# A change to a kernel

A Trainium2 kernel in raw Bass. Each change is traced through the code before it is run; then its result is given, and at the end why.

## The inputs

From the reference program:

~~~python
D_MODEL = 1024
BATCH = 1
SEQ = 256
DEPTH = 2
N_EVEN = (DEPTH + 1) // 2
N_ODD = DEPTH // 2
EPS = 1e-6
ROPE_THETA = 10000.0
Q_BLOCK = 128
GDN_HEADS = 4
GDN_DK = 128
GDN_DV = 128
GDN_CONV = 4
GDN_CHUNK = 64
GDN_QK = GDN_HEADS * GDN_DK
GDN_V = GDN_HEADS * GDN_DV
GDN_CONV_CH = 2 * GDN_QK + GDN_V
MOBA_HEADS = 4
MOBA_DH = 128
MOBA_BLOCK = 256
MOBA_TOPK = 3
MOBA_W = MOBA_HEADS * MOBA_DH
HY_SIZES = (GDN_CONV_CH, GDN_V, GDN_HEADS, GDN_HEADS, MOBA_W, MOBA_W, MOBA_W)
HY_IN = sum(HY_SIZES)
HY_SPLITS = tuple(int(i) for i in np.cumsum(HY_SIZES)[:-1])
HY_OUT = GDN_V + MOBA_W
MLA_HEADS = 8
MLA_Q_RANK = 512
MLA_KV_RANK = 256
MLA_NOPE = 128
MLA_ROPE = 64
MLA_V = 128
MLA_IN = MLA_Q_RANK + MLA_KV_RANK + MLA_ROPE
PEER_HEADS = 8
PEER_NKEYS = 128
PEER_EXPERTS = PEER_NKEYS * PEER_NKEYS
PEER_DKEY = 256
PEER_TOPK = 16
PEER_TOK_CHUNK = 128
GRID_W = 64
HEAD_DIM = 64
ATT_Q_HEADS = 8
ATT_KV_HEADS = 2
ATT_Q_W = ATT_Q_HEADS * HEAD_DIM
HY_WIDTH = 512
HY_ORDER = 2
def setup_inputs(seed=0):
    out = dict(first_inputs(seed))
    for name, value in second_inputs(seed + 1).items():
        if name != "x":
            out[name + "_2"] = value
    return out
def setup_inputs(seed=0):
    import zlib
    import numpy as np
    out = dict(_drawn_inputs(seed))
    spreads = {}
    factors = {'norm_mix': 4.912,
     'norm_ffn': 3.372,
     'gdn_o_norm': 6.533,
     'mla_q_norm': 8.0,
     'mla_kv_norm': 8.0,
     'ln_mix_2': 3.016,
     'attn_qnorm_2': 8.0,
     'attn_knorm_2': 8.0,
     'hy_b1_2': 5.589,
     'hy_b2_2': 4.136,
     'hy_b3_2': 3.303,
     'hy_freq_2': 8.0,
     'gla_b_lr_2': 2.879,
     'gla_onorm_2': 6.891,
     'ln_x_2': 8.0,
     'ln_mem_2': 8.0,
     'x_qnorm_2': 8.0,
     'x_knorm_2': 8.0,
     'ln_mlp_2': 3.728}
    for name, (base, spread) in spreads.items():
        noise = np.random.default_rng([zlib.crc32(name.encode()), seed]).standard_normal(out[name].shape)
        drawn = base * np.exp(spread * noise) if base else spread * noise
        out[name] = jnp.asarray(drawn.astype(out[name].dtype))
    for name, factor in factors.items():
        out[name] = (out[name] * factor).astype(out[name].dtype)
    return out
~~~

## The kernel

This version passes the check below. Parts that the changes do not touch are left out, as marked.

~~~python
from contextlib import ExitStack
import concourse.bass as bass
from concourse import mybir
import numpy as np
F32 = mybir.dt.float32
F32R = mybir.dt.float32r
I32 = mybir.dt.int32
U32 = mybir.dt.uint32
ALU = mybir.AluOpType
ACT = mybir.ActivationFunctionType
AX = mybir.AxisListType.X
P = 128
# ... lines 13 to 103 left out
def two_blocks(nc, a, upto=99):
    ctx = ExitStack()
    with ctx:
        S = Signals(nc, ctx)
# ... lines 108 to 163 left out
        TE, VE, SE, GE, SP = nc.tensor, nc.vector, nc.scalar, nc.gpsimd, nc.sync
# ... lines 165 to 186 left out
        before = {}
# ... lines 188 to 385 left out
        def pairs(m, lo=0, hi=None):
            hi = hi or m.shape[1]
            return [m[:, c:min(c + 2, hi), :] for c in range(lo, hi, 2)]
# ... lines 389 to 587 left out
        def plan_cols(name, w, lo, hi):
# ... lines 589 to 592 left out
            for n0 in range(lo, hi, per):
                n = min(per, hi - n0)
                plan(name, v[:, :, n0:n0 + n], kc, n)
        def plan_mod_early():
            v = a["mod_w"][0].rearrange("(c p) n -> p c n", p=P)
            for i in range(EARLY):
                for half in range(2):
                    plan("mod0", v[:, 4 * half:4 * half + 4, 512 * i:512 * i + 512], 4, 512)
                    after = {1: ones_sp, 5: x_sp}.get(2 * i + half)
                    if after:
                        before.setdefault(len(weights), []).append(after)
        def plan_hybrid():
            w = a["hy_w_in"][0]
            plan_cols("gdn_qk", w, 0, 256)
            before.setdefault(len(weights), []).append(inputs_sp)
            plan_cols("gdn_qk", w, 256, 512)
            plan_cols("gdn_qk", w, 512, 1024)
            plan("gdn_ba", w.rearrange("(c p) n -> p c n", p=P)[:, :, 2048:2056], DC, 8)
            plan_cols("gdn_v", w, 1024, 1536)
            plan_cols("gdn_z", w, 1536, 2048)
            plan_cols("moba_q", w, 2056, 2568)
            plan_cols("moba_k", w, 2568, 3080)
            plan_cols("moba_v", w, 3080, 3592)
            before.setdefault(len(weights), []).append(mod_sp)
            plan_cols("hy_out", a["hy_w_out"][0], 0, D)
        def plan_mla():
            plan_cols("mla_ckv", a["mla_w_in"][0], 512, 768)
            plan_cols("mla_cq", a["mla_w_in"][0], 0, 512)
            plan_cols("mla_kr", a["mla_kr"], 0, P)
            plan_cols("mla_kn", a["mla_ukn"], 0, 1024)
            plan_cols("mla_qr", a["mla_uqr"], 0, 512)
            plan_cols("mla_qn", a["mla_uqn"], 0, 512)
            plan_cols("mla_v", a["mla_uv"], 0, 1024)
            plan_cols("mla_qn", a["mla_uqn"], 512, 1024)
            plan_cols("mla_out", a["mla_w_out"][0], 0, D)
        def plan_peer(L):
            plan_cols("peer_q", a["peer_w_q"][L], 0, HP * P)
            plan("sub_keys", a["sub_keys"][L].rearrange("(c p) n -> p c n", p=P), HP, NKEY)
            before.setdefault(len(weights), []).append(lambda: peer_sp(L))
        def plan_second(L):
            w = a["w_in_2"][L]
            if L == 0:
                plan("hyena_net", None, 1, FT + 128, P, hyena_pieces(L))
                before.setdefault(len(weights), []).append(tables_sp)
            plan_cols("att_q", w, 0, 512)
            plan_cols("att_k", a["att_kdup"][L], 0, 256)
            plan_cols("att_v", w, 640, 768)
            plan_cols("hyena_in", w, 768, 2304)
            plan_cols("gla_qk", w, 2304, 2816)
            plan_cols("gla_v", w, 2816, 3328)
            plan_cols("gla_o", w, 3328, 3840)
            plan("gla_lr", None, DC, 64, P, decay_pieces(L))
            for i in range(3):
                if i == 2:
                    plan("mem", a["memT"].rearrange("(c p) n -> p c n", p=P), DC, T)
                plan_cols("gate", w, 3872 + i * D, 3872 + (i + 1) * D)
            for br in ("w_br_attn_2", "w_br_hyena_2", "w_br_gla_2"):
                plan_cols("branch", a[br][L], 0, D)
            plan_cols("x_k", a["x_wk_2"][L], 0, 512)
            plan_cols("mix_out", a["w_out_2"][L], 0, D)
            plan_cols("x_k", a["x_wk_2"][L], 512, D)
            plan_cols("x_v", a["x_wv_2"][L], 0, 512)
            plan_cols("x_q", a["x_wq_2"][L], 0, D)
            plan_cols("x_v", a["x_wv_2"][L], 512, D)
            if L < DEPTH - 1:
                before.setdefault(len(weights), []).append(windows_sp)
            plan_cols("x_o", a["x_wo_2"][L], 0, D)
            plan_cols("mlp1", a["mlp_w1_2"][L], 0, D_FF)
            plan_cols("mlp2", a["mlp_w2_2"][L], 0, 6 * P)
            if L < DEPTH - 1:
                plan("hyena_net", None, 1, FT + 128, P, hyena_pieces(L + 1))
            plan_cols("mlp2", a["mlp_w2_2"][L], 6 * P, D)
        DECAY = DC * 64
        def hyena_pieces(L):
            row = lambda v: v.rearrange("(a n) -> a n", a=1)
            return [(0, 64, 0, FT, a["hy_w3_2"][L]), (64, 1, 0, FT, row(a["hy_b3_2"][L])),
                    (0, 33, FT, 64, a["hy_w1_2"][L]), (0, 64, FT + 64, 64, a["hy_w2_2"][L])]
        def decay_pieces(L):
            row = lambda v: v.rearrange("(a n) -> a n", a=1)
            return [(0, P, 0, DC * 64, a["gla_lrdup"][L].rearrange("(c p) n -> p c n", p=P)),
                    (0, 16, DECAY, 256, a["gla_w_lr_2"][L, 0]), (16, 1, DECAY, 256, row(a["gla_b_lr_2"][L, 0])),
                    (32, 16, DECAY, 256, a["gla_w_lr_2"][L, 1]), (48, 1, DECAY, 256, row(a["gla_b_lr_2"][L, 1]))]
        condv = small[:, 8:16]
        mod_late_in = [big[:, SCR + 7216 + i * D:SCR + 7216 + (i + 1) * D] for i in range(2)]
        mod_late = [big[:, SCR + 9264 + i * D:SCR + 9264 + (i + 1) * D] for i in range(2)]
# ... lines 678 to 685 stand in the diff
                b = acquire("dve")
                for j in range(4):
                    m = mm(ps[:, b, j:j + 1], mod_total[i % 2][:, j * P:(j + 1) * P], C["ones"][:, 0:1],
                           start=True, stop=True)
                m.then_inc(S["tile_for_dve"], 1)
                frees(b, "mod_part")
        def mod_early_dve():
            def columns(i):
                c = slice(4 * i, 4 * i + 4)
                VE.tensor_tensor(modv[:, c], take("dve")[:, 0:4], V["mod_b"][:, c], ALU.add).then_inc(S["mod_part"], 1)
                VE.wait_ge(S["mod_part"], S.nth(VE, "mod_part"))
            for i in range(EARLY):
                for k in range(DC):
                    slot = 2 * i + k // 4
                    w = ring_slot(slot)[:, 0:RING_W // 2].rearrange("p (c n) -> p c n", c=4)[:, k % 4, :]
                    if k % 4 == 0:
                        VE.wait_ge(S[f"weights_in_{slot % RING}"], weights_in(slot))
                    signal = "mod_early" if k % 4 == 3 else "dve_step"
                    if k == 0:
                        VE.tensor_scalar(mod_total[i % 2], w, condv[:, k:k + 1], None, ALU.mult)\
                            .then_inc(S[signal], 1)
                    else:
                        VE.scalar_tensor_tensor(out=mod_total[i % 2], in0=w, scalar=condv[:, k:k + 1],
                            in1=mod_total[i % 2], op0=ALU.mult, op1=ALU.add).then_inc(S[signal], 1)
                    VE.wait_ge(S[signal], S.nth(VE, signal))
                if i >= 1:
                    columns(i - 1)
            columns(EARLY - 1)
            col = modv[:, 8:16]
            VE.scalar_tensor_tensor(out=col, in0=col, scalar=1.0, in1=V["norm_mix"][:, 0:8],
                op0=ALU.add, op1=ALU.mult).then_inc(S["dve_step"], 1)
            VE.wait_ge(S["dve_step"], S.nth(VE, "dve_step"))
        def mod_sp():
            mod = a["mod_w"][0].rearrange("(c p) n -> p c n", p=P)
            SP.wait_ge(S["roots_ready"], 2)
            for p in range(HMOD):
                if p >= 2:
                    SP.wait_ge(S["mod_sum"], p - 1)
                seg = 2 + p // DC
                SP.dma_start(mod_late_in[p % 2], mod[:, p % DC, seg * D:(seg + 1) * D])\
                    .then_inc(S[f"mod_in_{p % 2}"], 16)
        def mod_cols_pe(seg):
            TE.wait_ge(S["mod_sum"], DC * (seg + 1))
            b = acquire("act")
            for j in range(DC):
                m = mm(ps[:, b, j:j + 1], mod_late[seg % 2][:, j * P:(j + 1) * P], C["ones"][:, 0:1],
                       start=True, stop=True)
            m.then_inc(S["tile_for_act"], 1)
            frees(b, "mod_part")
        def mod_pieces_dve(lo, hi):
            for p in range(lo, hi):
                seg, c = p // DC, p % DC
                total, part = mod_late[seg % 2], mod_late_in[p % 2]
                VE.wait_ge(S[f"mod_in_{p % 2}"], 16 * (p // 2 + 1))
                if c == 0:
                    if seg >= 2:
                        VE.wait_ge(S["mod_part"], EARLY + seg - 1)
                    VE.tensor_scalar(total, part, condv[:, c:c + 1], None, ALU.mult).then_inc(S["mod_sum"], 1)
                else:
                    VE.scalar_tensor_tensor(out=total, in0=part, scalar=condv[:, c:c + 1], in1=total,
                        op0=ALU.mult, op1=ALU.add).then_inc(S["mod_sum"], 1)
                VE.wait_ge(S["mod_sum"], p + 1)
        def mod_cols_act(seg):
            c = 16 + DC * seg
            SE.activation(modv[:, c:c + DC], take("act")[:, 0:DC], ACT.Copy).then_inc(S["mod_part"], 1)
            SE.wait_ge(S["mod_part"], S.nth(SE, "mod_part"))
        def mod_dve(L, lo, hi):
            VE.wait_ge(S["mod_part"], EARLY + (hi - lo) // 2)
            m = modv[:, 48 * L:48 * L + 48]
            c = slice(4 * lo, 4 * hi)
            VE.tensor_tensor(m[:, c], m[:, c], V["mod_b"][:, 48 * L + 4 * lo:48 * L + 4 * hi],
                ALU.add).then_inc(S["dve_step"], 1)
            VE.wait_ge(S["dve_step"], S.nth(VE, "dve_step"))
            for which, norm in ((1, "norm_mix"), (4, "norm_ffn")):
                if 4 * lo <= 8 * which < 4 * hi:
                    col = m[:, 8 * which:8 * which + 8]
                    VE.scalar_tensor_tensor(out=col, in0=col, scalar=1.0, in1=V[norm][:, 8 * L:8 * L + 8],
                        op0=ALU.add, op1=ALU.mult).then_inc(S["dve_step"], 1)
                    VE.wait_ge(S["dve_step"], S.nth(VE, "dve_step"))
        def mod_from_sums_dve():
# ... lines 766 to 816 left out
        def rotate_pe(name, q, nchunk, rot, rows=P):
            TE.wait_ge(S[name], expected[name])
            for c0 in range(0, nchunk, 2):
                b = acquire("dve")
                for c in range(c0, min(c0 + 2, nchunk)):
                    m = mm(ps[:, b, (c - c0) * T:(c - c0 + 1) * T], rot, q[:, c, :], start=True, stop=True)
                m.then_inc(S["tile_for_dve"], 1)
                frees(b, "rotated")
        def rotate_dve(q, nchunk, cosv, sinv, tmp, name):
            for c0 in range(0, nchunk, 2):
                n = min(2, nchunk - c0)
                t = take("dve")[:, 0:n * T].rearrange("p (c n) -> p c n", n=T)
                bc = lambda v: v.unsqueeze(1).to_broadcast([P, n, T])
                VE.tensor_tensor(tmp[:, 0:n, :], t, bc(sinv), ALU.mult).then_inc(S["rotated"], 1)
                VE.wait_ge(S["rotated"], S.nth(VE, "rotated"))
                VE.tensor_tensor(q[:, c0:c0 + n, :], q[:, c0:c0 + n, :], bc(cosv), ALU.mult).then_inc(S["dve_step"],
                    1)
                VE.wait_ge(S["dve_step"], S.nth(VE, "dve_step"))
                signal = name if c0 + 2 >= nchunk else "dve_step"
                VE.tensor_tensor(q[:, c0:c0 + n, :], q[:, c0:c0 + n, :], tmp[:, 0:n, :], ALU.add).then_inc(S[signal],
                    1)
                VE.wait_ge(S[signal], S.nth(VE, signal))
        class Z:
            pass
        def hybrid_places():
            z = Z()
            at = lambda lo, n: big[:, SCR + lo:SCR + lo + n]
            parts = lambda v: v.rearrange("p (c n) -> p c n", n=T)
            z.pad = at(0, 12 * 260).rearrange("p (c n) -> p c n", n=260)
            z.conv = parts(at(3120, 3072))
            z.q, z.k, z.v = z.conv[:, 0:4, :], z.conv[:, 4:8, :], z.conv[:, 8:12, :]
            z.z, z.sq, z.rs = parts(at(6192, 1024)), parts(at(7216, 2048)), parts(at(9264, 2048))
            o = [11312]
            def small_place(n):
                o[0] += n
                return at(o[0] - n, n)
            by_tile = lambda n: small_place(2 * n).rearrange("p (m n) -> p m n", m=TM)
            z.ba, z.bb = by_tile(8), by_tile(8)
            z.g, z.beta, z.nbeta, z.ncum = by_tile(4), by_tile(4), by_tile(4), by_tile(4)
            z.al, z.cum, z.st = small_place(8), small_place(32), small_place(8)
            assert o[0] <= 11424
            z.ktm, z.kbeg, z.vb = (at(11424 + 1024 * k, 1024).rearrange("p (m h d) -> p m h d", m=TM, h=GH)
                                   for k in range(3))
            z.kdec = z.ktm
            z.dec, z.decT, z.R, z.N, z.NT = (at(14496 + 1024 * k, 1024).rearrange("p (g n) -> p g n", g=8)
                                             for k in range(5))
            z.wT = z.dec
            z.cos, z.sin, z.pos = (at(19616 + T * k, T) for k in range(3))
            assert 19616 + 3 * T <= SCR_N
            z.inv, z.qk, z.u = (uvr[:, 1024 * k:1024 * (k + 1)].rearrange("p (g n) -> p g n", g=8) for k in range(3))
            z.state, z.vnew = (uvr[:, 3072 + 512 * k:3584 + 512 * k].rearrange("p (h d) -> p h d", h=GH)
                               for k in range(2))
            z.o = parts(uvr[:, 4096:5120])
            z.t1, z.t2 = uvr[:, 5120:5376], uvr[:, 5376:5632]
            z.tmp = parts(uvr[:, 5632:6144])
            z.h_high = parts(uvr_r[:, 6144:8192])
            z.aq, z.ak = parts(at(0, 1024)), parts(at(1024, 1024))
            z.av = at(2048, 1024).rearrange("p (m n) -> p m n", m=TM)
            n_at = 14496 + 3 * 1024
            z.p = [parts(at(n_at + 512 * i, 512)) for i in range(2)]
            z.pt = [parts(at(n_at + 1024 + 512 * i, 512)) for i in range(2)]
            return z
        zh = hybrid_places()
        DK = 128
        lastdim = lambda v, n: v.unsqueeze(len(v.shape)).to_broadcast(list(v.shape) + [n])
        def hybrid_linears():
            x_high, x_low = zh.h_high, h_low
            yield from split_steps("gdn_qk", x_high, x_low, DC, 1024, "act", "qkv_out", first="x_split")
            yield from split_tm_steps("gdn_ba", x_high, x_low, 8, "dve", "ba_out")
            yield from split_steps("gdn_v", x_high, x_low, DC, 512, "act", "qkv_out")
            yield from split_steps("gdn_z", x_high, x_low, DC, 512, "act", "projections")
            yield from split_steps("moba_q", x_high, x_low, DC, 512, "act", "att_in")
            yield from split_steps("moba_k", x_high, x_low, DC, 512, "act", "att_in")
            yield from split_tm_steps("moba_v", x_high, x_low, 512, "act", "att_in")
        ROUNDS = 5
        MOD_PIECES = (5, 2, 5, 5, 0)
        MOD_BESIDE = (2, 2, 3)
        def hybrid_pe():
            z = zh
            run = hybrid_linears()
# ... lines 897 to 904 stand in the diff
            TE.wait_ge(S["gates_log"], S.nth(TE, "gates_log"))
            b = acquire("dve")
            for m_ in range(TM):
                mm(ps[:, b, 8 * m_:8 * m_ + 4], C["upto"], z.g[:, m_, :], start=True, stop=True)
                mm(ps[:, b, 8 * m_ + 4:8 * m_ + 8], C["later"], z.g[:, m_, :], start=True, stop=True)
            for c in range(NCH):
                r0 = GC * (c % 2)
                i = mm(ps[:, b, 16 + 4 * c:20 + 4 * c], C["blk"][:, r0:r0 + 1].to_broadcast([P, P]), z.g[:, c // 2, :],
                       start=True, stop=True)
            i.then_inc(S["tile_for_dve"], 1)
            frees(b, "gate_sums")
            TE.wait_ge(S["gate_masks"], S.nth(TE, "gate_masks"))
            for m_ in range(TM):
                b = acquire("dve")
                i = mm(ps[:, b, :], C["ones"], z.N[:, 4 * m_:4 * m_ + 4, :], start=True, stop=True)
                i.then_inc(S["tile_for_dve"], 1)
                frees(b, "gate_rows")
            linear()
            TE.wait_ge(S["qk_normed"], S.nth(TE, "qk_normed"))
            for src, pool, name in ((z.k, "act", "k_turned"), (z.v, "dve", "v_turned")):
                for m_ in range(TM):
                    b = acquire(pool)
                    for g in range(GH):
                        i = TE.transpose(ps[:, b, g * P:(g + 1) * P], src[:, g, m_ * P:(m_ + 1) * P], C["ident"])
                    i.then_inc(S[filled[pool]], 1)
                    frees(b, name)
            for lhs, rhs, name in ((z.k, z.k, "kk_out"), (z.k, z.q, "kq_out")):
                for m_ in range(TM):
                    b = acquire("dve")
                    tok = slice(m_ * P, (m_ + 1) * P)
                    for g in range(GH):
                        i = mm(ps[:, b, g * P:(g + 1) * P], lhs[:, g, tok], rhs[:, g, tok], start=True, stop=True)
                    i.then_inc(S["tile_for_dve"], 1)
                    frees(b, name)
            linear()
            TE.wait_ge(S["n_ready"], S.nth(TE, "n_ready"))
            for m_ in range(TM):
                b = acquire("act")
                for g in range(GH):
                    i = TE.transpose(ps[:, b, g * P:(g + 1) * P], z.N[:, 4 * m_ + g, :], C["ident"])
                i.then_inc(S["tile_for_act"], 1)
                frees(b, "powers")
            for r in range(ROUNDS):
                TE.wait_ge(S["powers"], expected["powers"])
                for lhs, rhs in ((z.NT, z.N),) + (((z.N, z.NT),) if r < ROUNDS - 1 else ()):
                    for m_ in range(TM):
                        b = acquire("act")
                        for g in range(4 * m_, 4 * m_ + 4):
                            i = mm(ps[:, b, (g % 4) * P:(g % 4 + 1) * P], lhs[:, g, :], rhs[:, g, :],
                                   start=True, stop=True)
                        i.then_inc(S["tile_for_act"], 1)
                        frees(b, "powers")
                squared = expected["powers"]
                if r == 3:
                    mod_cols_pe(0)
                linear()
                TE.wait_ge(S["powers"], squared)
                TE.wait_ge(S["inverse"], S.nth(TE, "inverse"))
                for m_ in range(TM):
                    b = acquire("dve")
                    for g in range(4 * m_, 4 * m_ + 4):
                        i = mm(ps[:, b, (g % 4) * P:(g % 4 + 1) * P], z.N[:, g, :], z.inv[:, g, :],
                               start=True, stop=True)
                    i.then_inc(S["tile_for_dve"], 1)
                    frees(b, "inverse_part")
            rotate_pe("att_in", z.aq, 4, C["rot128"])
            rotate_pe("att_in", z.ak, 4, C["rot128"])
            TE.wait_ge(S["inverse"], S.nth(TE, "inverse"))
            TE.wait_ge(S["k_scaled"], S.nth(TE, "k_scaled"))
            for m_ in range(TM):
                b = acquire("act")
                for g in range(GH):
                    i = mm(ps[:, b, g * P:(g + 1) * P], z.inv[:, 4 * m_ + g, :], z.vb[:, m_, g, :], start=True, stop=True)
                i.then_inc(S["tile_for_act"], 1)
                frees(b, "uw_out")
            for m_ in range(TM):
                b = acquire("act")
                for g in range(GH):
                    i = mm(ps[:, b, g * P:(g + 1) * P], z.kbeg[:, m_, g, :], z.inv[:, 4 * m_ + g, :],
                           start=True, stop=True)
# ... lines 985 to 1055 left out
        def hybrid_act():
# ... lines 1057 to 1062 left out
            SE.wait_ge(S["ones_in"], 16)
# ... lines 1064 to 1176 left out
        def hybrid_dve():
# ... lines 1178 to 1369 left out
            mod_dve(0, EARLY, 10)
# ... lines 1371 to 1375 left out
        def mla_places():
# ... lines 1377 to 1390 left out
            low = lambda lo, n: rest_r[:, lo * T:(lo + n) * T].rearrange("p (c n) -> p c n", n=T)
# ... lines 1392 to 1948 left out
        def ones_sp():
            SP.dma_start(consts[:, 0:2 * P], a["consts"][:, 0:2 * P]).then_inc(S["ones_in"], 16)
# ... lines 1951 to 1966 left out
        def second_places():
# ... lines 1968 to 1983 left out
            at = lambda lo, n: big[:, SCR + lo:SCR + lo + n]
# ... lines 1985 to 2021 left out
            split_at_ = lambda lo, n: rest_r[:, lo:lo + n].rearrange("p (c n) -> p c n", n=T)
# ... lines 2023 to 2440 left out
        def mixers_dve(L):
# ... lines 2442 to 2467 left out
            def conv_tap(j, lo, hi):
                for c in range(lo, hi):
# ... lines 2470 to 2475 left out
                VE.wait_ge(S["dve_step"], S.nth(VE, "dve_step", hi - lo))
# ... lines 2477 to 2952 left out
~~~

## The check

Each version is built for the chip and then run in the instruction-level simulator with its race detector on. The run must end, and the outputs must be finite and agree with the reference within bounds. A version can fail by a data race, a semaphore race, a deadlock, NaN or inf, wrong values, a read of memory that it has not written, or a refusal by the build. The simulator fills memory that was never written with NaN and refuses most reads of bytes that still belong to an earlier tile.

## Change 1, to the kernel above

~~~diff
--- before.py
+++ after.py
@@ -678,8 +678,8 @@
         HMOD = 3 * DC
         mod_total = [big[:, SCR + i * 512:SCR + (i + 1) * 512] for i in range(2)]
         EARLY = 4
-        def mod_early_pe():
-            for i in range(EARLY):
+        def mod_early_pe(lo, hi):
+            for i in range(lo, hi):
                 for half in range(2):
                     last_use(next_slot("mod0"), ("mod_early", 2 * i + half + 1))
                 TE.wait_ge(S["mod_early"], 2 * i + 2)
@@ -897,8 +897,10 @@
             def linear(n=1):
                 for _ in range(n):
                     next(run)
+            TE.wait_ge(S["ones_in"], 16)
+            mod_early_pe(0, 2)
             block_norm_pe(z.sq)
-            mod_early_pe()
+            mod_early_pe(2, EARLY)
             linear(7)
             TE.wait_ge(S["squares"], S.nth(TE, "squares", 3))
             norm_pe([[c] for c in range(8)], 8, C["ones"], z.sq)
~~~

### Trace

1. Hunk one turns `mod_early_pe()` into `mod_early_pe(lo, hi)`. The body is otherwise unchanged: `next_slot("mod0")`, `last_use`, the wait on `mod_early`, one `acquire("dve")` bank, four matmuls, `tile_for_dve`, `frees(b, "mod_part")`. Hunk two adds `TE.wait_ge(S["ones_in"], 16)`, runs i = 0, 1 before `block_norm_pe(z.sq)`, and runs i = 2, 3 after it. No shape, buffer or constant changes.

2. Are all four trips still made, with the right slots? `mod_early_pe(0, 2)` gives i = 0 (slots 0, 1, last uses at `mod_early` 1, 2) and i = 1 (slots 2, 3, last uses 3, 4). `mod_early_pe(2, EARLY)` gives i = 2 (values 5, 6) and i = 3 (7, 8). The formulas use the absolute i. The next printed weight user on TensorE is still `linear(7)`, so the mod0 slots keep their order 0 to 7, as `plan_mod_early` plans them.

3. Does each wait on `mod_early` mean the right total? VectorE increments it at k = 3 and k = 7, so two per i. Trip 0 waits for 2, trip 1 for 4, trip 2 for 6 and trip 3 for 8. At 2 i + 2 the total for i is complete, because VectorE waits on each of its own steps before starting the next.

4. Can a total be overwritten under the matmuls? `mod_total[i % 2]` is reused at i = 2. Before that, VectorE at the end of i = 1 runs `columns(0)`, whose `take("dve")` reads the tile TensorE signalled after its four matmuls. i = 3 writes buffer 1 only after `columns(1)`. The increment sits on the last matmul, and the Trainium skill's TensorE page states that matmuls start and complete in program order, so one increment covers all four.

5. Who writes the new early operand `C["ones"][:, 0:1]`? The first matmul formerly stood behind `block_norm_pe`, and now nothing of that precedes it. `ones_sp` loads `consts[:, 0:2 * P]` with `.then_inc(S["ones_in"], 16)`, and the added wait is for the full 16. The DMA page says only the full 16 means all data has landed. The map from "ones" to those columns is left out, but the DMA's name and signal match it. No other increment of `ones_in` is printed.

6. Can the new wait starve? `plan_mod_early` attaches `ones_sp` after planned slot 1, before slot 2. Slots 0 and 1 are the first loads and need no release. So `ones_in` reaches 16 without TensorE.

7. Could the early trips block the data that `block_norm_pe` needs? `x_sp` is attached after slot 5. If ring slots must be released for loads 4 and 5, the releases are `mod_early` 2 and 3, which VectorE reaches without TensorE, at the end of i = 0 and within i = 1. VectorE completes i = 1 (slots 2, 3), reaching 4, and `columns(0)` needs only TensorE trip 0. That trip no longer stands behind x. Trip 1 needs only 4, already reached. TensorE then enters `block_norm_pe`.

8. Does VectorE wait for the block norm before `mod_early_dve`? Then VectorE would wait for TensorE's norm while TensorE waits for `mod_early` >= 2, a cycle. The head of `hybrid_dve` is left out, and so is the body of `block_norm_pe`. Printed signs: x arrives after mod weights 0 to 5, and `mod_early_dve` ends by making `modv[:, 8:16]` times `norm_mix`, a factor that applying the norm would use. These signs favour the modulation first on VectorE, though they are not proof.

9. Does the order of banks still match the order of takes? Within `mod_part` the four frees stay in order. If the norm's tile is in the "act" pool, the dve sequence is unchanged. If it is in the "dve" pool, VectorE had to take it before `columns(0)` in the old order, and that would now stop as in step 8. `mod_sp` waits on `roots_ready` before writing over `z.sq`, which suggests ScalarE reads the norm sums for a square root, hence the act pool. The pool line is left out.

10. Neighbouring waits: `TE.wait_ge(S["squares"], S.nth(TE, "squares", 3))` follows `block_norm_pe` as before, so counts taken per engine by `nth` keep their order. `ones_in` uses a literal and shifts no count.

11. Forecast: a pass is likely. The riskiest new access is the first ones matmul ahead of the norm, closed by `TE.wait_ge(S["ones_in"], 16)`. The remaining risk is a deadlock, should the unseen VectorE head consume the norm before the modulation.

Verdict before the run: it passes the check (chance of passing: 80 in 100).

### Result

The version passed the check. It also gave the right result on a Trainium2 chip.

## Why change 1 passed

A near version failed with a data race:

~~~text
RaceCondition: Single-core race (core 0)
READ(consts_sb) without proper synchronization with prior op WRITE(consts_sb) that updates ones_in to 16, but this READ only waited on ones_in >= 0. The prior op is SDMA packets on HWDGE queue of SP (qSPDynamicHW) engines 0,1,2,3,4,5,6,7,8,9,10,11,12,13,14,15 (#3 on engine 0).
Prior Instruction I-36360 :  SP DMACopy out=[dt.float32@consts_sb_set:[[2946, 128], [1, 256]]] in=[dt.float32@consts_set:[[2946, 128], [1, 256]]] queue=qSPDynamicHW mode=Copy oob_is_err=True cce_op=AluOpType.bypass single_packet=False ant_dge_precooked=True  update:S[ones_in]+=16
[cut]
~~~

From that version to this one:

~~~diff
--- before.py
+++ after.py
@@ -898,4 +898,5 @@
                 for _ in range(n):
                     next(run)
+            TE.wait_ge(S["ones_in"], 16)
             mod_early_pe(0, 2)
             block_norm_pe(z.sq)
~~~

The risky place is the first matmul of `mod_early_pe(0, 2)`. Its operand `C["ones"][:, 0:1]` is now read before `block_norm_pe(z.sq)`, so whatever ordering that left-out body gave no longer comes first. The bytes come from `SP.dma_start(consts[:, 0:2 * P], ...)`, which ends with `.then_inc(S["ones_in"], 16)`. The added `TE.wait_ge(S["ones_in"], 16)` stands directly before the call that makes the read.

The near version differs only by lacking that line. Its message names a READ of `consts_sb` that "only waited on ones_in >= 0" against the SP write of 256 columns, I-36360, which matches `0:2 * P`. The reading instruction is cut off; it is likely a TensorE matmul on `C["ones"]`.

The deciding rule is in the Trainium skill's DMA page: only the full 16 means all data has landed. The message applies the same ordering.

The wait does not starve: `plan_mod_early` queues `ones_sp` after slot 1, before slot 2, behind loads that no TensorE use must release. The split keeps the absolute i, so the waits stay 2, 4, 6, 8 and `mod_total[i % 2]` is still guarded by `columns`. The simulator pass and the separate correct chip run are two results; the second is what speaks for the chip.

The trace in hindsight. Step 5 decided it: the new early operand, its writer and the full count of 16. 

Recounted: waits of 2, 4, 6, 8; `ones_sp` after slot 1; `x_sp` after slot 5; `z.sq` and `mod_late_in` both start at `SCR + 7216`.

Steps 8 and 9 rested on the left-out head of `hybrid_dve` and body of `block_norm_pe`. The pass settles that their order on VectorE does not deadlock with TensorE; with step 9's argument it also speaks against the "dve" pool for the norm's tile, though the pool line is not printed. Step 7's ring releases were conditional, since RING is not printed. The map from "ones" to the first columns, left open in step 5, is supported by the near version's message.

To carry over. When a block of matmuls is moved ahead of another block on the same engine, check for each operand that a wait for its load's full count still precedes the first read, and that the load can finish without anything that stands behind that wait on that engine.
